# A change to a kernel

A Trainium2 kernel in Tile for eight cores. Each change is traced through the code before it is run; then its result is given, and at the end why.

## The inputs

From the reference program:

~~~python
D_MODEL = 1024
BATCH = 1
SEQ = 1024
DEPTH = 2
CHUNK = 64
Q_BLOCK = 128
RMS_EPS = 1e-6
ROPE_BASE = 10000.0
RET_HEADS = 8
RET_QK_DIM = D_MODEL // RET_HEADS
RET_V_DIM = 2 * RET_QK_DIM
RET_QK_WIDTH = RET_HEADS * RET_QK_DIM
RET_WIDTH = RET_HEADS * RET_V_DIM
RET_IN = 2 * RET_QK_WIDTH + 2 * RET_WIDTH
MLA_HEADS = 8
MLA_NOPE = 128
MLA_ROPE = 64
MLA_V = 128
MLA_WIDTH = MLA_HEADS * MLA_V
Q_LORA = 384
KV_LORA = 256
MLA_IN = Q_LORA + MLA_WIDTH
kernel_name = 'yoco_retention_mla_sandwich'
_drawn_inputs = setup_float32
def setup_float32(seed: int = 0) -> dict:
    key = jax.random.key(0)
    ks = jax.random.split(key, 20)
    n_a = DEPTH // 2
    n_b = DEPTH - n_a
    f32 = jnp.float32
    def w(k, shape, fan_in):
        return jax.random.normal(k, shape, f32) * (fan_in ** -0.5)
    def gain(k, shape):
        return 1.0 + 0.02 * jax.random.normal(k, shape, f32)
    return {
        'x': jax.random.normal(ks[0], (BATCH, SEQ, D_MODEL), f32),
        'g_pre_a': gain(ks[1], (n_a, D_MODEL)),
        'w_in_a': w(ks[2], (n_a, D_MODEL, RET_IN), D_MODEL),
        'gn_gain_a': gain(ks[3], (n_a, RET_WIDTH)),
        'w_out_a': w(ks[4], (n_a, RET_WIDTH, D_MODEL), RET_WIDTH),
        'g_post_a': gain(ks[5], (n_a, D_MODEL)),
        'g_kv': gain(ks[6], (D_MODEL,)),
        'w_kv_a': w(ks[7], (D_MODEL, KV_LORA + MLA_ROPE), D_MODEL),
        'g_kv_lat': gain(ks[8], (KV_LORA,)),
        'w_uk': w(ks[9], (KV_LORA, MLA_HEADS * MLA_NOPE), KV_LORA),
        'w_uv': w(ks[10], (KV_LORA, MLA_WIDTH), KV_LORA),
        'g_pre_b': gain(ks[11], (n_b, D_MODEL)),
        'w_in_b': w(ks[12], (n_b, D_MODEL, MLA_IN), D_MODEL),
        'g_q_lat': gain(ks[13], (n_b, Q_LORA)),
        'w_uq': w(ks[14], (n_b, Q_LORA, MLA_HEADS * (MLA_NOPE + MLA_ROPE)), Q_LORA),
        'w_out_b': w(ks[15], (n_b, MLA_WIDTH, D_MODEL), MLA_WIDTH),
        'g_post_b': gain(ks[16], (n_b, D_MODEL)),
    }
def setup_float32(seed=0):
    import zlib
    import numpy as np
    out = dict(_drawn_inputs(seed))
    spreads = {}
    factors = {'gn_gain_a': 3.107,
     'g_post_a': 2.823,
     'g_kv': 3.754,
     'g_kv_lat': 3.33,
     'g_pre_b': 3.41,
     'g_q_lat': 5.023,
     'g_post_b': 4.973}
    for name, (base, spread) in spreads.items():
        noise = np.random.default_rng([zlib.crc32(name.encode()), seed]).standard_normal(out[name].shape)
        drawn = base * np.exp(spread * noise) if base else spread * noise
        out[name] = __import__('jax').numpy.asarray(drawn.astype(out[name].dtype))
    for name, factor in factors.items():
        out[name] = (out[name] * factor).astype(out[name].dtype)
    return out
def setup_inputs():
    return {k: jnp.asarray(v).astype(jnp.bfloat16) for k, v in setup_float32(0).items()}
~~~

## The kernel

This version passes the check below.

~~~python
import numpy as np
import ml_dtypes
import concourse.bass as bass
from concourse import mybir
from concourse.kernels.custom_comms.mesh import (
    tile_mesh_alltoall_device,
)
from concourse.libnrt import (
    PhysicalAddress,
    get_dma_mask_from_physical,
    logical_to_physical_core_id,
)
F32 = mybir.dt.float32
BF = mybir.dt.bfloat16
F16 = mybir.dt.float16
ALU = mybir.AluOpType
ACT = mybir.ActivationFunctionType
AX = mybir.AxisListType
GROUPS = [list(range(8))]
EPS = 1e-6
def input_shard_spec():
    return {}
def _tables():
    S, P = 1024, 128
    pos = np.arange(S, dtype=np.float64)
    log_g = np.log(1.0 - np.exp2(-5.0 - np.arange(8, dtype=np.float64)))
    m = np.arange(P)[:, None]
    n = np.arange(P)[None, :]
    loc = np.arange(P) - 64.0
    qs = np.exp(log_g[:, None] * loc[None])[:, :, None]
    ks = np.exp(-log_g[:, None] * loc[None])[:, :, None] * 128.0 ** -0.5
    g128 = np.broadcast_to(np.exp(128.0 * log_g)[:, None, None], (8, P, 1))
    pad = np.zeros((8, P, 5))
    dm = np.where(m // 64 > n // 64, 0.0, 1.0)[None] * np.where(
        (m > n)[None], np.exp(2.0 * log_g[:, None, None] * (m - n)[None]), 1.0)
    inv = 10000.0 ** (-np.arange(32, dtype=np.float64) / 32)
    ang = pos[:, None] * inv[None]
    cos, sin = np.cos(ang), np.sin(ang)
    kcs = np.concatenate([cos, cos, sin, sin], 1).reshape(8, P, 128)
    qt = np.concatenate([cos, cos, -sin, sin], 1).reshape(8, P, 128).transpose(0, 2, 1)
    percore = np.concatenate([dm, kcs, qt], 2).astype(np.float32)
    scales = np.concatenate([qs, ks, g128, pad], 2).astype(np.float32)
    inv = 10000.0 ** (-np.arange(64, dtype=np.float64) / 64)
    ang = pos[:, None] * inv[None]
    rt = np.stack([np.cos(ang), np.sin(ang)], 1).reshape(8, P, 2, 64).transpose(1, 0, 2, 3)
    rt = np.ascontiguousarray(rt).astype(np.float16)
    ident = np.eye(P)
    msk = np.where((m // 64 < n // 64), -1e30, 0.0)
    cst = np.concatenate([ident, msk], 1).astype(ml_dtypes.bfloat16)
    return percore, scales, rt, cst, ident.astype(np.float16)
def gather0(tc, dsts, srcs):
    def phys(lg, node):
        return logical_to_physical_core_id(lg, node, trn_type="TRN2")
    route = get_dma_mask_from_physical
    with tc.collective(replica_groups=GROUPS, shared_outs=dsts, sems=len(dsts)) as cc:
        for arm in tc.SwitchCoreId([mybir.EngineType.Pool], n=256):
            rank = arm.logical % 8
            node = arm.node_id_4 & 1
            base = arm.logical - rank
            if rank:
                to = phys(base, node)
                pa = PhysicalAddress.from_phys(to)
                for d, s, sem in zip(dsts, srcs, cc.sems):
                    cc.remote_dma(d[:, rank - 1], s, remote_sem=sem, pid=pa.pnc, routing_id=pa.rid,
                                  dma_engine_mask=route(arm.pa.phys, to))
            else:
                cc.wait_entry_barrier(synchronizes=dsts)
                n = sum(bin(route(phys(base + r, node), arm.pa.phys)).count("1") for r in range(1, 8))
                for d, sem in zip(dsts, cc.sems):
                    cc.wait_inc(sem, n, acquire=[d])
def kernel(tc, ins, outs):
    nc = tc.nc
    out = outs[0]
    percore, scales, rt, cst, id16 = _tables()
    NPC = percore.shape[2]
    d_pc = nc.inline_tensor(percore, name="percore_tab")
    d_sc = nc.inline_tensor(scales, name="scale_tab")
    d_rt = nc.inline_tensor(rt, name="ret_rope_tab")
    d_cst = nc.inline_tensor(cst, name="ident_mask_tab")
    d_id = nc.inline_tensor(id16, name="ident_half_tab")
    pid = nc.sync.partition_id()
    wp_cm = tc.sbuf_pool(name="w", bufs=1)
    ap_cm = tc.sbuf_pool(name="act", bufs=2)
    sp_cm = tc.sbuf_pool(name="small", bufs=4)
    xp_cm = tc.sbuf_pool(name="xp", bufs=1)
    wp, ap_, sp, xp = wp_cm.__enter__(), ap_cm.__enter__(), sp_cm.__enter__(), xp_cm.__enter__()
    x2 = ins["x"][0]
    wia = ins["w_in_a"][0]
    xo = wp.tile([128, 1024], BF, name="xo")
    xs = [wp.tile([128, 1024], BF, name=f"x{j}", tag=f"x{j}") for j in range(8)]
    cstt = wp.tile([128, 256], BF, name="cstt")
    ident, mask = cstt[:, 0:128], cstt[:, 128:256]
    idh = wp.tile([128, 128], F16, name="idh")
    pc = wp.tile([128, NPC], F32, name="pc")
    psc = wp.tile([128, 8], F32, name="psc")
    rtt = wp.tile([128, 8, 2, 64], F16, name="rtt")
    gpa = wp.tile([128, 8], BF, name="gpa")
    wraw = [wp.tile([128, 4, 768], BF, name=f"wraw{k}", tag=f"wr{k}") for k in range(2)]
    def load_win(a, n):
        rows = wia[a * 128:(a + n) * 128, :].rearrange("(k p) c -> p k c", p=128)
        if n == 1:
            for lo, nb, b0, c in ((256, 3, 1, 256), (0, 6, 0, 128)):
                nc.sync.dma_start(
                    out=wraw[a // 4][:, a % 4, lo:lo + 2 * c].rearrange("p (b c) -> p b c", b=2),
                    in_=rows.rearrange("p k (b c) -> p (k b) c", b=nb)[:, b0:b0 + 2, bass.ds(pid * c, c)])
        else:
            for lo, src, c in ((256, 2048, 256), (512, 4096, 256), (0, 0, 128), (128, 1024, 128)):
                nc.sync.dma_start(out=wraw[a // 4][:, a % 4:a % 4 + n, lo:lo + c], in_=rows[:, :, src:src + 8 * c][:, :, bass.ds(pid * c, c)])
    def load_x(j, eng=nc.sync):
        eng.dma_start(out=xs[j][:], in_=x2[j * 128:(j + 1) * 128, :])
    nc.scalar.dma_start(out=cstt[:], in_=d_cst[:, :])
    load_x(0, nc.scalar)
    load_x(1, nc.scalar)
    g8 = wp.tile([8, 128], BF, name="g8")
    nc.scalar.dma_start(out=g8[:], in_=ins["g_pre_a"][0].rearrange("(k p) -> k p", p=128))
    for a, n in ((0, 1), (1, 1), (2, 2), (4, 3), (7, 1)):
        load_win(a, n)
    nc.sync.dma_start(out=psc[:], in_=d_sc[bass.ds(pid, 1)].squeeze(0))
    load_x(2)
    load_x(3)
    nc.sync.dma_start(out=idh[:], in_=d_id[:, :])
    nc.sync.dma_start(out=rtt[:], in_=d_rt[:, :, :, :])
    load_x(4)
    nc.sync.dma_start(out=pc[:], in_=d_pc[bass.ds(pid, 1)].squeeze(0))
    for j in range(5, 8):
        load_x(j)
    nc.sync.dma_start(out=xo[:], in_=x2[bass.ds(pid * 128, 128), :])
    gng = wp.tile([128, 2], BF, name="gng")
    gkv = wp.tile([128, 8], BF, name="gkv")
    gpb = wp.tile([128, 8], BF, name="gpb")
    gql = wp.tile([128, 3], BF, name="gql")
    gkl = wp.tile([128, 2], BF, name="gkl")
    gpoa = wp.tile([128, 1024], BF, name="gpoa")
    gpob = wp.tile([128, 1024], BF, name="gpob")
    with nc.allow_non_contiguous_dma(reason="gains by partition"):
        nc.sync.dma_start(out=gng[:], in_=ins["gn_gain_a"][0][bass.ds(pid * 256, 256)].rearrange("(k p) -> p k", p=128))
    with nc.allow_non_contiguous_dma(reason="gains by partition"):
        nc.sync.dma_start(out=gkv[:], in_=ins["g_kv"].rearrange("(k p) -> p k", p=128))
        nc.sync.dma_start(out=gpb[:], in_=ins["g_pre_b"][0].rearrange("(k p) -> p k", p=128))
    wka = wp.tile([128, 8, 320], BF, name="wka")
    nc.sync.dma_start(out=wka[:], in_=ins["w_kv_a"].rearrange("(k p) c -> p k c", p=128))
    wib3 = ins["w_in_b"][0].rearrange("(k p) c -> p k c", p=128)
    wibq = wp.tile([128, 8, 384], BF, name="wibq")
    nc.sync.dma_start(out=wibq[:], in_=wib3[:, :, 0:384])
    wuq = wp.tile([128, 3, 8, 192], BF, name="wuq")
    nc.sync.dma_start(out=wuq[:], in_=ins["w_uq"][0].rearrange("(k p) (h c) -> p k h c", p=128, h=8))
    woa = [xp.tile([128, 4, 1024], BF, name=f"woa{k}") for k in range(4)]
    for k in range(4):
        nc.sync.dma_start(out=woa[k][:], in_=ins["w_out_a"][0][k * 512:(k + 1) * 512, :].rearrange("(k p) c -> p k c", p=128))
    with nc.allow_non_contiguous_dma(reason="gains by partition"):
        nc.sync.dma_start(out=gql[:], in_=ins["g_q_lat"][0].rearrange("(k p) -> p k", p=128))
        nc.sync.dma_start(out=gkl[:], in_=ins["g_kv_lat"].rearrange("(k p) -> p k", p=128))
    nc.sync.dma_start(out=gpoa[:], in_=ins["g_post_a"][0:1, :].to_broadcast([128, 1024]))
    wibg = wp.tile([128, 8, 1024], BF, name="wibg")
    wuk, wuv, wob = [], [], []
    def late_loads():
        for nm, lst, base in (("w_uk", wuk, 0), ("w_uv", wuv, 1)):
            t = wp.tile([128, 2, 1024], BF, name=nm, tag=f"wr{base}")
            nc.sync.dma_start(out=t[:], in_=ins[nm].rearrange("(a p) c -> p a c", p=128))
            lst.extend([t[:, 0, :], t[:, 1, :]])
    def later_loads(after):
        for a in range(2):
            hold(nc.sync.dma_start(out=wibg[:, 4 * a:4 * a + 4, :], in_=wib3[:, 4 * a:4 * a + 4, 384:1408]), after)
        for h in range(8):
            t = wp.tile([128, 1024], BF, name=f"wob{h}", tag=f"x{h}")
            d = nc.sync.dma_start(out=t[:], in_=ins["w_out_b"][0][h * 128:(h + 1) * 128, :])
            hold(d, after)
            wob.append(t)
        d = nc.sync.dma_start(out=gpob[:], in_=ins["g_post_b"][0:1, :].to_broadcast([128, 1024]))
        hold(d, after)
    def hold(d, after):
        tc.add_manual_dep(d.ins, after.ins.name, mybir.DependencyInfo(mybir.DependencyClass.Sync, mybir.DependencyReason.DATA), reason="load after exchange")
    neghalf = wp.tile([128, 8], F32, name="neghalf")
    nc.gpsimd.memset(neghalf[:], -0.5)
    def rsqrt(o, i):
        return nc.gpsimd.tensor_tensor(out=o, in0=i, in1=neghalf[:, 0:1], op=ALU.pow)
    def rsqrt_of(o, i, c, tag, op=ALU.add):
        m = sp.tile([128, 1], F32, name="m" + tag)
        if op == ALU.add and not isinstance(c, float):
            nc.gpsimd.tensor_tensor(out=m[:], in0=i, in1=c, op=op)
        else:
            nc.gpsimd.tensor_scalar(out=m[:], in0=i, scalar1=c, scalar2=None, op0=op)
        return rsqrt(o, m[:])
    gnf = wp.tile([128, 2], F32, name="gnf")
    r8 = wp.tile([128, 8], F32, name="r8")
    sq8 = wp.tile([128, 8], F32, name="sq8")
    sk8 = wp.tile([128, 8], F32, name="sk8")
    rh8 = wp.tile([128, 8], F32, name="rh8")
    ss8 = wp.tile([128, 8], F32, name="ss8")
    ms8 = wp.tile([128, 8], F32, name="ms8")
    ms4 = wp.tile([128, 8], F32, name="ms4")
    def stats(j0, j1):
        c = slice(j0, j1)
        for j in range(j0, j1):
            junk = ap_.tile([128, 1024], BF, name="junk", bufs=1)
            if j in (2, 3):
                nc.vector.scalar_tensor_tensor(out=junk[:], in0=xs[j][:], scalar=1.0, in1=xs[j][:], op0=ALU.mult, op1=ALU.mult, accum_out=ss8[:, j:j + 1])
            else:
                nc.scalar.activation(out=junk[:], in_=xs[j][:], func=ACT.Square, accum_out=ss8[:, j:j + 1])
        nc.vector.tensor_scalar(out=ms8[:, c], in0=ss8[:, c], scalar1=1.0 / 1024, scalar2=EPS, op0=ALU.mult, op1=ALU.add)
        nc.gpsimd.tensor_tensor(out=r8[:, c], in0=ms8[:, c], in1=neghalf[:, c], op=ALU.pow)
        nc.vector.tensor_scalar(out=sq8[:, c], in0=r8[:, c], scalar1=psc[:, 0:1], scalar2=None, op0=ALU.mult)
        nc.vector.tensor_scalar(out=sk8[:, c], in0=r8[:, c], scalar1=psc[:, 1:2], scalar2=None, op0=ALU.mult)
        nc.vector.tensor_scalar(out=ms4[:, c], in0=ms8[:, c], scalar1=4.0, scalar2=None, op0=ALU.mult)
        nc.vector.tensor_scalar(out=rh8[:, c], in0=r8[:, c], scalar1=0.5, scalar2=None, op0=ALU.mult)
    win = [xp.tile([128, 768], F16, name=f"win{k}") for k in range(8)]
    ysend = wp.tile([128, 8, 256], F16, name="ysend")
    yin = wp.tile([128, 8, 256], F16, name="yin")
    ps_cm = tc.psum_pool(name="ps", bufs=1)
    pp = ps_cm.__enter__()
    BUFS = {"A": 2, "B": 1, "C": 2, "D": 1, "E": 1, "F": 1}
    def bank(shape, dt, name, tag):
        return pp.tile(shape, dt, name=name, tag=tag, bufs=BUFS[tag])
    if True:
        xT, pqk, pvg, ev, Rs = {}, {}, {}, {}, {}
        def transposes(j):
            p = bank([128, 8, 128], BF, "xTp", "C")
            for k in range(8):
                mm = nc.tensor.transpose(p[:, k, :], xs[j][:, k * 128:(k + 1) * 128], ident)
            xT[j] = xp.tile([128, 8, 128], BF, name=f"xT{j % 4}", tag=f"xT{j % 4}")
            (nc.scalar.copy if j >= 5 else nc.vector.tensor_copy)(out=xT[j][:], in_=p[:])
            return mm
        def alloc(j):
            pqk[j] = bank([128, 256], F32, "pqk", "E" if j == 1 else "B")
            pvg[j] = bank([128, 512], F32, "pvg", "A")
        def project(j, k, part):
            if part >= 2:
                c = slice(256 * (part - 2), 256 * (part - 1))
                return nc.tensor.matmul(pvg[j][:, c], lhsT=xT[j][:, k, :], rhs=win[k][:, 256 * (part - 1):256 * part], start=(k == 0), stop=(k == 7))
            if part == 0:
                return nc.tensor.matmul(pqk[j][:], lhsT=xT[j][:, k, :], rhs=win[k][:, 0:256], start=(k == 0), stop=(k == 7))
            else:
                nc.tensor.matmul(pvg[j][:], lhsT=xT[j][:, k, :], rhs=win[k][:, 256:768], start=(k == 0), stop=(k == 7))
        qrs = {}
        def evac(j):
            if j < 2:
                evac_vg(j)
                evac_qk(j)
            else:
                evac_qk(j)
                evac_vg(j)
        def evac_qk(j):
            qk = ap_.tile([128, 2, 2, 64], F16, name="qk")
            nc.scalar.activation(out=qk[:, 0].rearrange("p a b -> p (a b)"), in_=pqk[j][:, 0:128], func=ACT.Copy, scale=sq8[:, j:j + 1])
            nc.scalar.activation(out=qk[:, 1].rearrange("p a b -> p (a b)"), in_=pqk[j][:, 128:256], func=ACT.Copy, scale=sk8[:, j:j + 1])
            evac_rope(j, qk)
        def evac_vg(j):
            v = ap_.tile([128, 256], F16, name="v", bufs=4)
            nc.scalar.activation(out=v[:], in_=pvg[j][:, 0:256], func=ACT.Copy, scale=r8[:, j:j + 1])
            th = ap_.tile([128, 256], F16, name="th")
            nc.scalar.activation(out=th[:], in_=pvg[j][:, 256:512], func=ACT.Tanh, scale=rh8[:, j:j + 1])
            u = ap_.tile([128, 256], F32, name="u", bufs=4)
            nc.vector.scalar_tensor_tensor(out=u[:], in0=th[:], scalar=1.0, in1=pvg[j][:, 256:512], op0=ALU.add, op1=ALU.mult)
            ev[j] = (v, u)
        def evac_rope(j, qk):
            t1 = ap_.tile([128, 2, 2, 64], F16, name="t1")
            t2 = ap_.tile([128, 2, 2, 64], F16, name="t2")
            qr = ap_.tile([128, 2, 2, 64], F16, name="qr", bufs=4)
            cosb = rtt[:, j, 0:1, :].to_broadcast([128, 4, 64])
            sinb = rtt[:, j, 1:2, :].to_broadcast([128, 4, 64])
            f4 = "p a b c -> p (a b) c"
            nc.vector.tensor_tensor(out=t1[:].rearrange(f4), in0=qk[:].rearrange(f4), in1=cosb, op=ALU.mult)
            nc.vector.tensor_tensor(out=t2[:].rearrange(f4), in0=qk[:].rearrange(f4), in1=sinb, op=ALU.mult)
            nc.vector.tensor_tensor(out=qr[:, :, 0], in0=t1[:, :, 0], in1=t2[:, :, 1], op=ALU.subtract)
            nc.vector.tensor_tensor(out=qr[:, :, 1], in0=t1[:, :, 1], in1=t2[:, :, 0], op=ALU.add)
            qrs[j] = qr
        ph = {}
        def phase1(j):
            qr = qrs[j]
            qkTp = bank([128, 2, 128], F16, "qkTp", "C")
            for a in range(2):
                nc.tensor.transpose(qkTp[:, a, :], qr[:, a].rearrange("p a b -> p (a b)"), idh[:])
            qkT = ap_.tile([128, 2, 128], F16, name="qkT")
            (nc.scalar.copy if j >= 5 else nc.vector.tensor_copy)(out=qkT[:], in_=qkTp[:])
            ph[j] = qkT
        def phase1b(j):
            (v, u), qr = ev[j], qrs[j]
            qkT = ph[j]
            sT = bank([128, 128], F32, "sT", "D" if j < 7 else "B")
            mm = nc.tensor.matmul(sT[:], lhsT=qkT[:, 1, :], rhs=qkT[:, 0, :], start=True, stop=True)
            if j < 7:
                R = bank([128, 256], F32, "R", "F")
                if j > 0:
                    nc.tensor.matmul(R[:], lhsT=idh[:], rhs=Rs[j][:], start=True, stop=False)
                nc.tensor.matmul(R[:], lhsT=qr[:, 1].rearrange("p a b -> p (a b)"), rhs=v[:], start=(j == 0), stop=True)
                Rs[j + 1] = ap_.tile([128, 256], F16, name="Rsb")
                nc.scalar.activation(out=Rs[j + 1][:], in_=R[:], func=ACT.Copy, scale=psc[:, 2:3])
            PT = ap_.tile([128, 128], F16, name="PT")
            nc.vector.tensor_tensor(out=PT[:], in0=sT[:], in1=pc[:, 0:128], op=ALU.mult)
            ph[j] = (qkT, PT)
            return mm
        def phase2(j):
            v, u = ev[j]
            qkT, PT = ph[j]
            O = bank([128, 256], F32, "O", "E" if j < 7 else "A")
            if j > 0:
                nc.tensor.matmul(O[:], lhsT=qkT[:, 0, :], rhs=Rs[j][:], start=True, stop=False)
            mm = nc.tensor.matmul(O[:], lhsT=PT[:], rhs=v[:], start=(j == 0), stop=True)
            st = sp.tile([128, 6], F32, name="st")
            nc.vector.bn_stats(out=st[:], in_=O[:])
            mv = sp.tile([128, 2], F32, name="mv")
            nc.vector.bn_aggr(out=mv[:], in_=st[:])
            ve = sp.tile([128, 1], F32, name="ve")
            nc.vector.tensor_scalar(out=ve[:], in0=mv[:, 1:2], scalar1=EPS, scalar2=ms4[:, j:j + 1], op0=ALU.add, op1=ALU.mult)
            rs = sp.tile([128, 1], F32, name="rs")
            pw = rsqrt(rs[:], ve[:])
            def fold(eng, i):
                w_, g_ = ((wka, gkv), (wibq, gpb))[i // 8]
                k = i % 8
                return eng.tensor_scalar(out=w_[:].bitcast(F16)[:, k, :], in0=w_[:, k, :], scalar1=g_[:, k:k + 1], scalar2=None, op0=ALU.mult)
            if 1 <= j < 5:
                for i in range(3):
                    hold(fold(nc.gpsimd, 4 * (j - 1) + i) if j < 4 or i < 2 else fold(nc.vector, 14), pw)
                hold(fold(nc.vector, 4 * (j - 1) + 3), pw)
            z1 = ap_.tile([128, 256], F32, name="z1")
            nc.vector.scalar_tensor_tensor(out=z1[:], in0=O[:], scalar=mv[:, 0:1], in1=u[:], op0=ALU.subtract, op1=ALU.mult)
            ph[j] = (z1, rs)
            return mm
        def phase3(j):
            z1, rs = ph[j]
            z = ap_.tile([128, 256], F16, name="z")
            zs[j] = nc.scalar.activation(out=z[:], in_=z1[:], func=ACT.Copy, scale=rs[:])
            yTp = bank([128, 2, 128], F16, "yTp", "C")
            for a in range(2):
                mm = nc.tensor.transpose(yTp[:, a, :], z[:, a * 128:(a + 1) * 128], idh[:])
            if 3 <= j < 6:
                for a in range(2):
                    nc.scalar.activation(out=ysend[:, j, a * 128:(a + 1) * 128], in_=yTp[:, a, :], func=ACT.Copy, scale=gnf[:, a:a + 1])
                return mm
            nc.vector.tensor_tensor(out=ysend[:, j, :].rearrange("p (a n) -> p a n", a=2), in0=yTp[:], in1=gng[:].unsqueeze(2).to_broadcast([128, 2, 128]), op=ALU.mult)
            return mm
        wla, wlb = wka[:].bitcast(F16), wibq[:].bitcast(F16)
        aq = xp.tile([128, 384], F32, name="aq")
        ak = xp.tile([128, 320], F32, name="ak")
        sx = sp.tile([128, 1], F32, name="sx")
        xoT = xp.tile([128, 8, 128], BF, name="xoT")
        def x_transposes():
            p = bank([128, 8, 128], BF, "xoTp", "C")
            for k in range(8):
                nc.tensor.transpose(p[:, k, :], xo[:, k * 128:(k + 1) * 128], ident)
            nc.scalar.copy(out=xoT[:], in_=p[:])
            junk = ap_.tile([128, 1024], BF, name="junk", bufs=1)
            nc.scalar.activation(out=junk[:], in_=xo[:], func=ACT.Square, accum_out=sx[:])
        zs = {}
        xmm = [(n, wl, acc, k) for n, wl, acc in ((320, wla, ak), (384, wlb, aq)) for k in range(8)]
        xps = {}
        def x_part(count, after):
            for i in range(count):
                n, wl, acc, k = xmm.pop(0)
                if k == 0:
                    xps[n] = bank([128, n], F32, "pa", "F" if n == 320 else "D")
                mm = nc.tensor.matmul(xps[n][:], lhsT=xoT[:, k, :], rhs=wl[:, k, :], start=(k == 0), stop=(k == 7))
                if i == 0:
                    hold(mm, after)
                xps["last"] = mm
                if k == 7:
                    hold(nc.scalar.copy(out=acc[:], in_=xps[n][:]), zs[7])
        wqr = wp.tile([128, 3, 8, 128], BF, name="wqr")
        warm = wp.tile([128, 512], BF, name="warm")
        nc.vector.memset(warm[:], 0.0)
        pwarm = bank([128, 512], F32, "pwarm", "F")
        def warmers(n, after=None, w=512):
            pwarm = bank([128, 512], F32, "pwarm", "F")
            for i in range(n):
                mm = nc.tensor.matmul(pwarm[:, 0:w], lhsT=warm[:, 0:128], rhs=warm[:, 0:w], start=True, stop=True)
                if i == 0 and after is not None:
                    hold(mm, after)
        warmers(7)
        transposes(0)
        tr = transposes(1)
        pg8 = bank([128, 8], BF, "pg8", "D")
        nc.tensor.transpose(pg8[:], g8[:], ident[0:8, 0:8])
        nc.vector.tensor_copy(out=gpa[:], in_=pg8[:])
        warmers(4, tr)
        stats(0, 2)
        alloc(0)
        alloc(1)
        for k in range(8):
            nc.vector.tensor_scalar(out=win[k][:], in0=wraw[k // 4][:, k % 4, :], scalar1=gpa[:, k:k + 1], scalar2=None, op0=ALU.mult)
            for j in range(2):
                project(j, k, 1)
                mm = project(j, k, 0)
            if k < 3:
                warmers(2, mm, 256)
        transposes(2)
        stats(2, 4)
        transposes(3)
        evac(0)
        def late(j):
            if j == 3:
                late_loads()
                for a in range(3):
                    nc.vector.tensor_copy(out=wqr[:, a, :, 0:64], in_=wuq[:, a, :, 128:192])
                    nc.vector.tensor_copy(out=wqr[:, a, :, 64:96], in_=wuq[:, a, :, 160:192])
                    nc.vector.tensor_copy(out=wqr[:, a, :, 96:128], in_=wuq[:, a, :, 128:160])
            if j == 2:
                x_transposes()
        def proj(j, part):
            for k in range(8):
                project(j, k, part)
        for j in range(5):
            phase1(j)
            evac(j + 1)
            alloc(j + 2)
            proj(j + 2, 1)
            phase1b(j)
            if j == 1:
                nc.vector.tensor_copy(out=gnf[:], in_=gng[:])
            if j in (0, 1):
                stats(2 * j + 4, 2 * j + 6)
            proj(j + 2, 0)
            phase2(j)
            if j > 0:
                phase3(j - 1)
            if j + 4 < 8:
                transposes(j + 4)
            late(j)
        phase1(5)
        evac(6)
        alloc(7)
        proj(7, 0)
        phase1b(5)
        proj(7, 2)
        evac_qk(7)
        phase2(5)
        phase1(6)
        phase3(4)
        proj(7, 3)
        phase1(7)
        phase1b(6)
        phase2(6)
        evac_vg(7)
        phase1b(7)
        phase3(5)
        phase3(6)
        last = phase2(7)
        mm7 = phase3(7)
        x_part(5, last)
        x_part(11, mm7)
        warmers(11, xps["last"], 256)
    tile_mesh_alltoall_device(tc, yin[:], ysend[:], replica_groups=GROUPS)
    gf = wp.tile([128, 5], F32, name="gf")
    nc.vector.tensor_copy(out=gf[:, 0:3], in_=gql[:])
    nc.vector.tensor_copy(out=gf[:, 3:5], in_=gkl[:])
    ones = wp.tile([128, 128], F16, name="ones")
    nc.gpsimd.memset(ones[:], 1.0)
    tT = xp.tile([128, 8, 128], F16, name="tT", tag="xT0")
    h1 = wp.tile([128, 1024], F16, name="h1")
    def quarters(mm, gain, tag, each=None):
        s4 = sp.tile([128, 3, 4], F32, name="s4" + tag)
        t = []
        for qd in range(4):
            c = slice(qd * 256, (qd + 1) * 256)
            py = bank([128, 256], F32, "py", "AABD"[qd])
            mm(py, c)
            tt = ap_.tile([128, 256], F16, name="tt" + tag, bufs=4)
            jk = ap_.tile([128, 512], BF, name="jk")
            def squares():
                nc.scalar.activation(out=jk[:, 0:256], in_=py[:], func=ACT.Square, scale=1.0 / 32, accum_out=s4[:, 0, qd:qd + 1])
            if each is None:
                squares()
            nc.vector.tensor_tensor(out=tt[:], in0=py[:], in1=gain[:, c], op=ALU.mult)
            if each is not None:
                squares()
            t.append(tt)
            if each is not None:
                each(qd, c, tt, s4)
        return t, s4
    def y_scale(ssum, tag):
        r2 = sp.tile([128, 1], F32, name="r" + tag)
        rsqrt_of(r2[:], ssum, EPS, "2" + tag)
        return r2
    def residual(t, r2, res, dst, after=None):
        for qd in range(4):
            c = slice(qd * 256, (qd + 1) * 256)
            i = nc.vector.scalar_tensor_tensor(out=dst[:, c], in0=t[qd][:], scalar=r2[:], in1=res[:, c], op0=ALU.mult, op1=ALU.add)
            if after is not None:
                hold(i, after)
    wgh = wibg[:].bitcast(F16)
    def mm_a(py, c):
        for kt in range(16):
            mm = nc.tensor.matmul(py[:], lhsT=yin[:, kt // 2, (kt % 2) * 128:(kt % 2 + 1) * 128],
                                  rhs=woa[kt // 4][:, kt % 4, c], start=(kt == 0), stop=(kt == 15))
            if not wob:
                later_loads(mm)
    plq = bank([128, 384], F32, "plq", "E")
    plk = bank([128, 320], F32, "plk", "F")
    last_lat = []
    def lat_part(qd, c, tt, s4):
        p = bank([128, 2, 128], F16, "tTp", "C")
        for a in range(2):
            nc.tensor.transpose(p[:, a, :], tt[:, a * 128:(a + 1) * 128], idh[:])
        k2 = slice(2 * qd, 2 * qd + 2)
        nc.vector.tensor_copy(out=tT[:, k2, :], in_=p[:])
        for pl, wl in ((plq, wlb), (plk, wla)):
            for k in (2 * qd, 2 * qd + 1):
                last_lat.append(nc.tensor.matmul(pl[:], lhsT=tT[:, k, :], rhs=wl[:, k, :], start=(k == 0), stop=(k == 7)))
        jk = ap_.tile([128, 512], BF, name="jk")
        nc.scalar.activation(out=jk[:, 0:256], in_=tt[:], func=ACT.Square, scale=(EPS / 1024) ** 0.5, accum_out=s4[:, 1, qd:qd + 1])
        if qd < 2:
            for k in range(4 * qd, 4 * qd + 4):
                nc.vector.tensor_scalar(out=wgh[:, k, :], in0=wibg[:, k, :], scalar1=gpb[:, k:k + 1], scalar2=None, op0=ALU.mult)
        jv = ap_.tile([128, 256], BF, name="jv")
        nc.vector.scalar_tensor_tensor(out=jv[:], in0=tt[:], scalar=2 * EPS / 1024, in1=xo[:, c], op0=ALU.mult, op1=ALU.mult, accum_out=s4[:, 2, qd:qd + 1])
    t, s4 = quarters(mm_a, gpoa, "a", lat_part)
    s1 = sp.tile([128, 3], F32, name="s1a")
    nc.vector.reduce_sum(out=s1[:, 0:1], in_=s4[:, 0, :], axis=AX.X)
    r2 = y_scale(s1[:, 0:1], "a")
    nc.vector.reduce_sum(out=s1[:, 1:3], in_=s4[:, 1:3, :], axis=AX.X)
    sxe = sp.tile([128, 1], F32, name="sxe")
    nc.vector.tensor_scalar(out=sxe[:], in0=sx[:], scalar1=EPS / 1024, scalar2=EPS * EPS, op0=ALU.mult, op1=ALU.add)
    lk = ap_.tile([128, 320], F16, name="lk", bufs=1)
    lq = ap_.tile([128, 384], F16, name="lq", bufs=1)
    lq_i = nc.vector.scalar_tensor_tensor(out=lq[:], in0=plq[:], scalar=r2[:], in1=aq[:], op0=ALU.mult, op1=ALU.add)
    lk_i = nc.vector.scalar_tensor_tensor(out=lk[:], in0=plk[:], scalar=r2[:], in1=ak[:], op0=ALU.mult, op1=ALU.add)
    e1 = sp.tile([128, 1], F32, name="e1")
    nc.gpsimd.tensor_scalar(out=e1[:], in0=s1[:, 1:2], scalar1=r2[:], scalar2=s1[:, 2:3], op0=ALU.mult, op1=ALU.add)
    em = sp.tile([128, 1], F32, name="em")
    nc.gpsimd.tensor_scalar(out=em[:], in0=e1[:], scalar1=r2[:], scalar2=sxe[:], op0=ALU.mult, op1=ALU.add)
    def keep_warm(n, after):
        p = bank([128, 256], F32, "pwarm", "B")
        for i in range(n):
            mm = nc.tensor.matmul(p[:], lhsT=warm[:, 0:128], rhs=warm[:, 0:256], start=True, stop=True)
            if i == 0:
                hold(mm, after)
    lat = wp.tile([128, 6, 128], F16, name="lat")
    def norm_scale(src, n, tag):
        jk = ap_.tile([128, 512], BF, name="jk")
        s2 = sp.tile([128, 1], F32, name="s" + tag)
        nc.scalar.activation(out=jk[:, 0:n], in_=src, func=ACT.Square, scale=n ** -0.5, accum_out=s2[:])
        r = sp.tile([128, 1], F32, name="r" + tag)
        return r, rsqrt_of(r[:], s2[:], em[:], "v" + tag)
    def diag(r, tag, after=None):
        dg = ap_.tile([128, 128], F16, name="dg" + tag, bufs=1)
        i = nc.vector.tensor_scalar(out=dg[:], in0=idh[:], scalar1=r[:], scalar2=None, op0=ALU.mult)
        if after is not None:
            hold(i, after)
        return dg
    def transposed(src, n, a0, g0, tag, dg=None, after=None):
        p = bank([128, n // 128, 128], F16 if dg is None else F32, "p" + tag, "C")
        for a in range(n // 128):
            if dg is None:
                mm = nc.tensor.transpose(p[:, a, :], src[:, a * 128:(a + 1) * 128], idh[:])
            else:
                mm = nc.tensor.matmul(p[:, a, :], lhsT=src[:, a * 128:(a + 1) * 128], rhs=dg[:], start=True, stop=True)
                hold(mm, after)
        if dg is None:
            i = nc.vector.tensor_tensor(out=lat[:, a0:a0 + n // 128, :], in0=p[:], in1=gf[:, g0:g0 + n // 128].unsqueeze(2).to_broadcast([128, n // 128, 128]), op=ALU.mult)
        else:
            for a in range(n // 128):
                i = nc.scalar.activation(out=lat[:, a0 + a, :], in_=p[:, a, :], func=ACT.Copy, scale=gf[:, g0 + a:g0 + a + 1])
        return mm, i
    keep_warm(3, last_lat[-1])
    rq, pwq = norm_scale(lq[:], 384, "q")
    mm, ev_k = transposed(lk[:, 0:256], 256, 0, 3, "k")
    rk, pwk = norm_scale(lk[:, 0:256], 256, "k")
    kr = ap_.tile([128, 64], F16, name="kr")
    a1 = ap_.tile([128, 64], F32, name="a1")
    a2 = ap_.tile([128, 64], F32, name="a2")
    hold(nc.vector.tensor_tensor(out=a1[:], in0=lk[:, 256:320], in1=pc[:, 128:192], op=ALU.mult), ev_k)
    hold(nc.vector.tensor_tensor(out=a2[:], in0=lk[:, 256:320], in1=pc[:, 192:256], op=ALU.mult), ev_k)
    nc.vector.tensor_tensor(out=kr[:, 0:32], in0=a1[:, 0:32], in1=a2[:, 32:64], op=ALU.subtract)
    nc.vector.tensor_tensor(out=kr[:, 32:64], in0=a1[:, 32:64], in1=a2[:, 0:32], op=ALU.add)
    r1 = sp.tile([128, 1], F32, name="r1")
    hold(rsqrt_of(r1[:], em[:], 1.0 / EPS, "1", ALU.mult), pwk)
    xp_cm.__exit__(None, None, None)
    lp_cm = tc.sbuf_pool(name="lp", bufs=1, reuse_waits="tile")
    lp = lp_cm.__enter__()
    u2 = lp.tile([128, 8, 128], F16, name="u2")
    ks = lp.tile([128, 8, 2, 128], F16, name="ks")
    ki = lp.tile([128, 8, 2, 128], F16, name="ki")
    qst = lp.tile([128, 2, 8, 128], F16, name="qs")
    qit = lp.tile([128, 2, 8, 128], F16, name="qi")
    qs2, qi = [qst[:, a] for a in range(2)], [qit[:, a] for a in range(2)]
    vs = lp.tile([128, 8, 128], F16, name="vs")
    vi = lp.tile([128, 8, 128], F16, name="vi")
    os_ = lp.tile([128, 8, 128], F16, name="os_")
    oi = lp.tile([128, 8, 128], F16, name="oi")
    every = [t[:].rearrange("p r a n -> p (r a n)").bitcast(BF)[:, 0:1792].rearrange("p (r c) -> p r c", r=7) for t in (ks, qst, ki, qit)]
    dgq = diag(rq, "q")
    dgk = diag(rk, "k")
    rbp = bank([128, 128], F32, "rb", "C")
    rb_mm = nc.tensor.matmul(rbp[:], lhsT=ones[:], rhs=dgk[:], start=True, stop=True)
    rbk = ap_.tile([128, 128], F32, name="rbk", bufs=1)
    rb_done = nc.vector.tensor_copy(out=rbk[:], in_=rbp[:])
    pk = []
    for hf in range(2):
        pk.append(bank([128, 4, 128], F32, "pk", "A"))
        for h in range(4):
            for a in range(2):
                mm = nc.tensor.matmul(pk[hf][:, h, :], lhsT=wuk[a][:, (hf * 4 + h) * 128:(hf * 4 + h + 1) * 128], rhs=lat[:, a, :], start=(a == 0), stop=(a == 1))
        if hf == 0:
            mm, ev_lat = transposed(lq[:], 384, 3, 0, "q", dgq, mm)
    hold(rb_mm, mm)
    lat_mm = rb_mm
    def v_part(hf, tag, after):
        pv = bank([128, 4, 128], F32, "pv", tag)
        for a in range(2):
            v_mm = nc.tensor.matmul(pv[:], lhsT=lat[:, a, :], rhs=wuv[a][:, hf * 512:(hf + 1) * 512], start=(a == 0), stop=(a == 1))
            hold(v_mm, after)
        return v_mm, nc.scalar.activation(out=vs[:, hf * 4:hf * 4 + 4, :], in_=pv[:], func=ACT.Copy, scale=rk[:])
    def k_evac(hf):
        h4 = slice(hf * 4, hf * 4 + 4)
        return nc.vector.tensor_tensor(out=ks[:, h4, 0, :], in0=pk[hf][:], in1=rbk[:].unsqueeze(1).to_broadcast([128, 4, 128]), op=ALU.mult)
    i = k_evac(0)
    dr1 = diag(r1, "1", i)
    krp = bank([128, 128], F32, "krp", "C")
    for a in range(2):
        hold(nc.tensor.matmul(krp[a * 64:(a + 1) * 64, :], lhsT=kr[:], rhs=dr1[:], start=True, stop=True), rb_mm)
    hold(k_evac(1), i)
    nc.scalar.copy(out=lat[:, 2, :], in_=krp[:])
    kv_done = nc.vector.tensor_copy(out=ks[:, :, 1, :], in_=lat[:, 2:3, :].to_broadcast([128, 8, 128]))
    for slot, tags, wt in ((1, "EB", wqr), (0, "FD", wuq)):
        for hf in range(2):
            h4 = slice(hf * 4, hf * 4 + 4)
            pq = bank([128, 4, 128], F32, "pq", tags[hf])
            for h in range(4):
                for a in range(3):
                    qm = nc.tensor.matmul(pq[:, h, :], lhsT=wt[:, a, hf * 4 + h, 0:128], rhs=lat[:, 3 + a, :], start=(a == 0), stop=(a == 2))
            if slot:
                rope_i = nc.vector.tensor_tensor(out=qs2[1][:, h4], in0=pq[:], in1=pc[:, 256:384].unsqueeze(1).to_broadcast([128, 4, 128]), op=ALU.mult)
            else:
                ev_q = (nc.vector.tensor_copy if hf else nc.scalar.copy)(out=qs2[0][:, h4], in_=pq[:])
    v_mm, i = v_part(0, "A", qm)
    v_mm, i = v_part(1, "A", qm)
    pairs = [(ki[:].rearrange("p r a n -> p r (a n)"), ks[:].rearrange("p r a n -> p r (a n)")), (qi[1], qs2[1]), (qi[0], qs2[0]), (vi[:], vs[:])]
    with tc.collective(replica_groups=GROUPS, shared_outs=[d for d, _ in pairs], sems=4) as cc:
        incs = [cc.remote_dma_broadcast_einops(d, a, remote_sem=sem, rearrange="R P S F -> S P R F") for (d, a), sem in zip(pairs, cc.sems)]
        for (d, _), sem, inc in zip(pairs, cc.sems, incs):
            cc.wait_inc(sem, inc, acquire=[d])
    dr12 = ap_.tile([128, 128], F16, name="dr12", bufs=1)
    hold(nc.vector.tensor_scalar(out=dr12[:], in0=idh[:], scalar1=r1[:], scalar2=r2[:], op0=ALU.mult, op1=ALU.mult), kv_done)
    hn = wp.tile([128, 8, 128], F16, name="hn")
    for hf in range(2):
        k4 = slice(hf * 4, hf * 4 + 4)
        hnp = bank([128, 4, 128], F32, "hnp", "C")
        for k in range(4):
            kk = hf * 4 + k
            hold(nc.tensor.matmul(hnp[:, k, :], lhsT=xo[:, kk * 128:(kk + 1) * 128], rhs=dr1[:], start=True, stop=False), v_mm)
            hn_mm = nc.tensor.matmul(hnp[:, k, :], lhsT=t[kk // 2][:, (kk % 2) * 128:(kk % 2 + 1) * 128], rhs=dr12[:], start=False, stop=True)
        hn_i = (nc.vector.tensor_copy if hf else nc.scalar.copy)(out=hn[:, k4], in_=hnp[:])
    residual(t, r2, xo, h1, rope_i)
    def gate(h, tag, after):
        pg = bank([128, 128], F32, "pg", tag)
        for k in range(8):
            mm = nc.tensor.matmul(pg[:], lhsT=wgh[:, k, h * 128:(h + 1) * 128], rhs=hn[:, k, :], start=(k == 0), stop=(k == 7))
            if k == 0:
                hold(mm, after)
        th2 = ap_.tile([128, 128], F16, name="th2")
        nc.scalar.activation(out=th2[:], in_=pg[:], func=ACT.Tanh, scale=0.5)
        nc.vector.scalar_tensor_tensor(out=u2[:, h], in0=th2[:], scalar=1.0, in1=pg[:], op0=ALU.add, op1=ALU.mult)
    SC = 192.0 ** -0.5
    negone = wp.tile([128, 1], F32, name="negone")
    nc.vector.memset(negone[:], -1.0)
    nb = no = 0
    sct, ptt = {}, {}
    def scores(j):
        nonlocal nb
        if j == 0:
            return scores01()
        blocks = []
        m2 = sp.tile([128, 2], F32, name="mx2")
        for b in range(0, j + 1, 4):
            e = min(b + 4, j + 1)
            sc = bank([128, 4, 128], F32, "sc", "ABAD"[nb % 4])
            nb += 1
            last = e == j + 1
            nc.tensor.matmul(sc[:, 0:e - b, :], lhsT=qi[0][:, j, :], rhs=ki[:, b:e, 0, :], start=True, stop=False)
            nc.tensor.matmul(sc[:, 0:e - b, :], lhsT=qi[1][:, j, :], rhs=ki[:, b:e, 1, :], start=False, stop=not last)
            if last:
                mm = nc.tensor.matmul(sc[:, j - b, :], lhsT=ident, rhs=mask, start=False, stop=True)
            nc.vector.reduce_max(out=m2[:, b // 4:b // 4 + 1], in_=sc[:, 0:e - b, :], axis=AX.XY)
            blocks.append((b, e, sc))
        nm = sp.tile([128, 1], F32, name="nm")
        if len(blocks) == 2:
            nc.vector.tensor_scalar(out=nm[:], in0=m2[:, 0:1], scalar1=m2[:, 1:2], scalar2=-SC, op0=ALU.max, op1=ALU.mult)
        else:
            nc.vector.tensor_scalar(out=nm[:], in0=m2[:, 0:1], scalar1=-SC, scalar2=None, op0=ALU.mult)
        sct[j] = (blocks, nm)
        return mm
    def scores01():
        nonlocal nb
        sc = bank([128, 4, 128], F32, "sc", "ABAD"[nb % 4])
        nb += 1
        m2 = sp.tile([128, 2], F32, name="mx2")
        for j, b in ((0, 0), (1, 1)):
            nc.tensor.matmul(sc[:, b:b + j + 1, :], lhsT=qi[0][:, j, :], rhs=ki[:, 0:j + 1, 0, :], start=True, stop=False)
            nc.tensor.matmul(sc[:, b:b + j + 1, :], lhsT=qi[1][:, j, :], rhs=ki[:, 0:j + 1, 1, :], start=False, stop=False)
            mm = nc.tensor.matmul(sc[:, b + j, :], lhsT=ident, rhs=mask, start=False, stop=True)
        for j, b in ((0, 0), (1, 1)):
            nc.vector.reduce_max(out=m2[:, j:j + 1], in_=sc[:, b:b + j + 1, :], axis=AX.XY)
        nm = sp.tile([128, 2], F32, name="nm2")
        nc.vector.tensor_scalar(out=nm[:], in0=m2[:], scalar1=-SC, scalar2=None, op0=ALU.mult)
        sct[0] = (sc, nm)
        return mm
    def softmax01():
        sc, nm = sct[0]
        sm = sp.tile([128, 2], F32, name="sm")
        Pt = ap_.tile([128, 8, 128], F16, name="Pt", bufs=3)
        ri = sp.tile([128, 2], F32, name="ri2")
        for j, b in ((0, 0), (1, 1)):
            nc.scalar.activation(out=Pt[:, b:b + j + 1, :], in_=sc[:, b:b + j + 1, :], func=ACT.Exp, scale=SC, bias=nm[:, j:j + 1], accum_out=sm[:, j:j + 1])
        nc.vector.reciprocal(out=ri[:], in_=sm[:])
        for j, b in ((0, 0), (1, 1)):
            nc.vector.tensor_scalar(out=Pt[:, b:b + j + 1, :], in0=Pt[:, b:b + j + 1, :], scalar1=ri[:, j:j + 1], scalar2=0.5, op0=ALU.mult, op1=ALU.mult)
        ptt[0] = ([(0, 3, sc)], Pt, None)
    def softmax(j):
        if j == 0:
            return softmax01()
        blocks, nm = sct[j]
        sm = sp.tile([128, 2], F32, name="sm")
        Pt = ap_.tile([128, 8, 128], F16, name="Pt", bufs=3)
        for b, e, sc in blocks:
            nc.scalar.activation(out=Pt[:, b:e, :], in_=sc[:, 0:e - b, :], func=ACT.Exp, scale=SC, bias=nm[:], accum_out=sm[:, b // 4:b // 4 + 1])
        ri = sp.tile([128, 1], F32, name="ri")
        if len(blocks) == 2:
            s1 = sp.tile([128, 1], F32, name="s1")
            nc.gpsimd.tensor_tensor(out=s1[:], in0=sm[:, 0:1], in1=sm[:, 1:2], op=ALU.add)
            nc.gpsimd.tensor_tensor(out=ri[:], in0=s1[:], in1=negone[:], op=ALU.pow)
        else:
            nc.vector.reciprocal(out=ri[:], in_=sm[:, 0:1])
        if j < 3:
            nc.vector.tensor_scalar(out=Pt[:, 0:j + 1, :], in0=Pt[:, 0:j + 1, :], scalar1=ri[:], scalar2=0.5, op0=ALU.mult, op1=ALU.mult)
            ptt[j] = (blocks, Pt, None)
            return
        dp = ap_.tile([128, 128], F16, name="dp")
        nc.gpsimd.tensor_scalar(out=dp[:], in0=idh[:], scalar1=ri[:], scalar2=0.5, op0=ALU.mult, op1=ALU.mult)
        ptt[j] = (blocks, Pt, dp)
    def transp(j):
        blocks, Pt, dp = ptt[j]
        PTs = ap_.tile([128, 8, 128], F16, name="PTs")
        for b, e, _ in blocks:
            ptp = bank([128, 4, 128], F16, "ptp", "C")
            for i in range(b, e):
                mm = nc.tensor.transpose(ptp[:, i - b, :], Pt[:, i, :], idh[:])
            (nc.scalar.copy if b and j < 7 else nc.vector.tensor_copy)(out=PTs[:, b:e], in_=ptp[:, 0:e - b])
        ptt[j] = (PTs, dp)
        return mm
    def values(j):
        nonlocal no
        PTs, dp = ptt[j]
        oT = bank([128, 2, 128], F32, "oT", "FE"[no % 2])
        no += 1
        if j == 0:
            for d, b, e in ((0, 0, 1), (1, 1, 3)):
                for i in range(b, e):
                    mm = nc.tensor.matmul(oT[:, d, :], lhsT=vi[:, i - b, :], rhs=PTs[:, i, :], start=(i == b), stop=(i == e - 1))
            nc.scalar.copy(out=os_[:, 0:2, :], in_=oT[:])
            return mm
        if j >= 3:
            nc.tensor.matmul(oT[:, 1, :], lhsT=ones[:], rhs=dp[:], start=True, stop=True)
        for i in range(j + 1):
            mm = nc.tensor.matmul(oT[:, 0, :], lhsT=vi[:, i, :], rhs=PTs[:, i, :], start=(i == 0), stop=(i == j))
        if j >= 3:
            ob = ap_.tile([128, 2, 128], F32, name="ob")
            nc.scalar.copy(out=ob[:], in_=oT[:])
            nc.gpsimd.tensor_tensor(out=os_[:, j, :], in0=ob[:, 0, :], in1=ob[:, 1, :], op=ALU.mult)
        else:
            nc.scalar.copy(out=os_[:, j, :], in_=oT[:, 0, :])
        return mm
    for h in range(2):
        gate(h, "EF"[h], hn_mm)
    order = [0, 3, 7, 6, 5, 4, 2]
    NT = len(order)
    scores(order[0])
    last_s = scores(order[1])
    softmax(order[0])
    gate(2, "E", last_s)
    for n in range(NT + 1):
        if n + 2 < NT:
            scores(order[n + 2])
        if n + 1 < NT:
            softmax(order[n + 1])
        if n < NT:
            last_o = transp(order[n])
        if n > 0:
            last_o = values(order[n - 1])
        if n in (3, 5):
            gate(3 + (n > 3), "C", last_o)
    for h in (5, 6, 7):
        gate(h, "ABA"[h - 5], last_o)
    keep_warm(6, last_o)
    tile_mesh_alltoall_device(tc, oi[:], os_[:], replica_groups=GROUPS)
    res = wp.tile([128, 1024], BF, name="res")
    yT = ap_.tile([128, 8, 128], F16, name="yT", bufs=1)
    for hf in range(2):
        h4 = slice(hf * 4, hf * 4 + 4)
        nc.vector.tensor_tensor(out=yT[:, h4], in0=oi[:, h4], in1=u2[:, h4], op=ALU.mult)
    def mm_b(py, c):
        for h in range(8):
            nc.tensor.matmul(py[:], lhsT=yT[:, h, :], rhs=wob[h][:, c], start=(h == 0), stop=(h == 7))
    t, s4 = quarters(mm_b, gpob, "z")
    s1 = sp.tile([128, 1], F32, name="s1z")
    nc.vector.reduce_sum(out=s1[:], in_=s4[:, 0, :], axis=AX.X)
    residual(t, y_scale(s1[:], "z"), h1, res)
    qs = [slice(qd * 256, (qd + 1) * 256) for qd in range(4)]
    gather0(tc, every, [res[:, c] for c in qs])
    for hf in range(2):
        hc = slice(hf * 512, (hf + 1) * 512)
        nc.scalar.dma_start(out=out[0][0:128, hc], in_=res[:, hc])
    for qd, c in enumerate(qs):
        nc.sync.dma_start(out=out[0][128:1024, c].rearrange("(r p) f -> p r f", p=128), in_=every[qd])
    for cm in (ps_cm, lp_cm, sp_cm, ap_cm, wp_cm):
        cm.__exit__(None, None, None)
~~~

## The check

Each version is built for the chip and then run in the instruction-level simulator with its race detector on. The run must end, and the outputs must be finite and agree with the reference within bounds. A version can fail by a data race, a semaphore race, a deadlock, NaN or inf, wrong values, a read of memory that it has not written, or a refusal by the build. The simulator fills memory that was never written with NaN and refuses most reads of bytes that still belong to an earlier tile. Tile gives a tile its slot at its first write; tiles of one tag take their slots in the order in which the code first writes them, while other ready work may be reordered; a deadlock over slots is found when the kernel is built.

## Change 1, to the kernel above

~~~diff
--- before.py
+++ after.py
@@ -470,8 +470,8 @@
         r2 = sp.tile([128, 1], F32, name="r" + tag)
         rsqrt_of(r2[:], ssum, EPS, "2" + tag)
         return r2
-    def residual(t, r2, res, dst, after=None):
-        for qd in range(4):
+    def residual(t, r2, res, dst, after=None, qds=range(4)):
+        for qd in qds:
             c = slice(qd * 256, (qd + 1) * 256)
             i = nc.vector.scalar_tensor_tensor(out=dst[:, c], in0=t[qd][:], scalar=r2[:], in1=res[:, c], op0=ALU.mult, op1=ALU.add)
             if after is not None:
@@ -551,6 +551,7 @@
                 i = nc.scalar.activation(out=lat[:, a0 + a, :], in_=p[:, a, :], func=ACT.Copy, scale=gf[:, g0 + a:g0 + a + 1])
         return mm, i
     keep_warm(3, last_lat[-1])
+    keep_warm(4, last_lat[-1])
     rq, pwq = norm_scale(lq[:], 384, "q")
     mm, ev_k = transposed(lk[:, 0:256], 256, 0, 3, "k")
     rk, pwk = norm_scale(lk[:, 0:256], 256, "k")
@@ -588,8 +589,12 @@
         pk.append(bank([128, 4, 128], F32, "pk", "A"))
         for h in range(4):
             for a in range(2):
-                mm = nc.tensor.matmul(pk[hf][:, h, :], lhsT=wuk[a][:, (hf * 4 + h) * 128:(hf * 4 + h + 1) * 128], rhs=lat[:, a, :], start=(a == 0), stop=(a == 1))
+                m = nc.tensor.matmul(pk[hf][:, h, :], lhsT=wuk[a][:, (hf * 4 + h) * 128:(hf * 4 + h + 1) * 128], rhs=lat[:, a, :], start=(a == 0), stop=(a == 1))
+                if hf == 1:
+                    hold(m, mm)
+        mm = m
         if hf == 0:
+            keep_warm(1, mm)
             mm, ev_lat = transposed(lq[:], 384, 3, 0, "q", dgq, mm)
     hold(rb_mm, mm)
     lat_mm = rb_mm
@@ -598,7 +603,10 @@
         for a in range(2):
             v_mm = nc.tensor.matmul(pv[:], lhsT=lat[:, a, :], rhs=wuv[a][:, hf * 512:(hf + 1) * 512], start=(a == 0), stop=(a == 1))
             hold(v_mm, after)
-        return v_mm, nc.scalar.activation(out=vs[:, hf * 4:hf * 4 + 4, :], in_=pv[:], func=ACT.Copy, scale=rk[:])
+        vh = vs[:, hf * 4:hf * 4 + 4, :]
+        if hf:
+            return v_mm, nc.vector.tensor_scalar(out=vh, in0=pv[:], scalar1=rk[:], scalar2=None, op0=ALU.mult)
+        return v_mm, nc.scalar.activation(out=vh, in_=pv[:], func=ACT.Copy, scale=rk[:])
     def k_evac(hf):
         h4 = slice(hf * 4, hf * 4 + 4)
         return nc.vector.tensor_tensor(out=ks[:, h4, 0, :], in0=pk[hf][:], in1=rbk[:].unsqueeze(1).to_broadcast([128, 4, 128]), op=ALU.mult)
@@ -620,7 +628,7 @@
             if slot:
                 rope_i = nc.vector.tensor_tensor(out=qs2[1][:, h4], in0=pq[:], in1=pc[:, 256:384].unsqueeze(1).to_broadcast([128, 4, 128]), op=ALU.mult)
             else:
-                ev_q = (nc.vector.tensor_copy if hf else nc.scalar.copy)(out=qs2[0][:, h4], in_=pq[:])
+                ev_q = nc.scalar.copy(out=qs2[0][:, h4], in_=pq[:])
     v_mm, i = v_part(0, "A", qm)
     v_mm, i = v_part(1, "A", qm)
     pairs = [(ki[:].rearrange("p r a n -> p r (a n)"), ks[:].rearrange("p r a n -> p r (a n)")), (qi[1], qs2[1]), (qi[0], qs2[0]), (vi[:], vs[:])]
@@ -639,7 +647,8 @@
             hold(nc.tensor.matmul(hnp[:, k, :], lhsT=xo[:, kk * 128:(kk + 1) * 128], rhs=dr1[:], start=True, stop=False), v_mm)
             hn_mm = nc.tensor.matmul(hnp[:, k, :], lhsT=t[kk // 2][:, (kk % 2) * 128:(kk % 2 + 1) * 128], rhs=dr12[:], start=False, stop=True)
         hn_i = (nc.vector.tensor_copy if hf else nc.scalar.copy)(out=hn[:, k4], in_=hnp[:])
-    residual(t, r2, xo, h1, rope_i)
+    residual(t, r2, xo, h1, rope_i, (0, 1))
+    ra = (t, r2, xo, h1)
     def gate(h, tag, after):
         pg = bank([128, 128], F32, "pg", tag)
         for k in range(8):
@@ -780,6 +789,7 @@
     for h in (5, 6, 7):
         gate(h, "ABA"[h - 5], last_o)
     keep_warm(6, last_o)
+    residual(*ra, last_o, (2, 3))
     tile_mesh_alltoall_device(tc, oi[:], os_[:], replica_groups=GROUPS)
     res = wp.tile([128, 1024], BF, name="res")
     yT = ap_.tile([128, 8, 128], F16, name="yT", bufs=1)
~~~

### Trace

1. Hunks, in order.
 - `residual` gains `qds=range(4)`; no buffer changes.
 - `keep_warm(4, last_lat[-1])` adds a second `pwarm` tile, tag B (one slot).
 - In the `pk` loop the matmul result becomes `m`. For `hf == 1` each `m` is held behind `mm`, `mm = m` follows the loops, and `keep_warm(1, mm)` is added for `hf == 0`. Tags touched: A, B and, through `transposed`, C.
 - `v_part(1)` evacuates on VectorE with `tensor_scalar` from `pv` into `vs[:, 4:8, :]`.
 - `ev_q` for `hf == 1` moves to ScalarE.
 - The first `residual` covers columns 0:512 and `ra` saves the operands; a second call after the attention covers 512:1024.

2. `residual` signature. The z call `residual(t, y_scale(s1[:], "z"), h1, res)` leaves `after=None` and all four quarters. `residual(t, r2, xo, h1, rope_i, (0, 1))` binds `qds=(0, 1)`. `residual(*ra, last_o, (2, 3))` expands to t, r2, xo, h1, then `after=last_o`, `qds=(2, 3)`. Every name binds to its intended parameter.

3. Does the extra tag-B tile block anything? B has one slot. Before it come `py` of quarter 2 (read by `squares()` and by the multiply into `tt`) and the `pwarm` of `keep_warm(3, ...)`. The 4-matmul tile needs only the 3 earlier matmuls finished, and its hold is on `last_lat[-1]`, already emitted. It writes `p[:]`, [128, 256] F32 = 1 KiB, within one 2 KiB bank. `warm` was zeroed by `nc.vector.memset(warm[:], 0.0)`. The one-matmul tile follows it, held on the last `pk[0]` matmul; the next B tile is `pq` in slot 1, `hf == 1`, later in code. By itself B forms a chain running forward.

4. The `pk` loop by hand, `hf = 0`. `pk[0]` takes tag A. For h = 0..3 and a = 0, 1 there are eight matmuls into [128, 4, 128] F32 = 2 KiB, with no hold. `mm = m` is the h=3, a=1 matmul. Then `keep_warm(1, mm)`, then `mm, ev_lat = transposed(lq[:], 384, 3, 0, "q", dgq, mm)`: three matmuls against `dgq` into a tag-C tile [128, 3, 128] F32 (1.5 KiB), each held behind `pk[0]`'s last. Call the last of these Q2; `mm` is now Q2.

5. `hf = 1`. `pk[1]` takes the other A slot. All eight matmuls run `hold(m, mm)` with `mm` = Q2, since `mm` is not reassigned inside the h and a loops. So `pk[1]`'s first matmul waits for Q2. Afterwards `mm = m` is `pk[1]`'s last matmul, P15.

6. What then waits on P15? `hold(rb_mm, mm)` makes `rb_mm` wait for P15, as before. `rb_mm` is `nc.tensor.matmul(rbp[:], lhsT=ones[:], rhs=dgk[:], ...)`, written in the code before the whole `pk` loop. It is the first write of `rbp`, tag C.

7. The question is whether tag C orders `rbp` against the q tile. Tag C has two slots. Its first writes in code order here are: the k transpose in `transposed(lk[:, 0:256], ..., "k")`, then `rb_mm` for `rbp`, then the q matmuls for the q tile, then `krp`. Tiles of one tag are first written in the order in which the code writes them. So the q tile's first write, Q0, comes only after `rb_mm`, even if a slot is free; the hold on `rb_mm` does not move `rbp` behind the q tile in that order.

8. Before the change: `rb_mm` waits for P15, and P15 waits only for `wuk`, `lat[:, 0:2, :]` and its A slot, so the order is `pk[0]`, `pk[1]`, `rb_mm`, Q0..Q2. No edge ran from `pk[1]` back to Q2, and the chain ended.

9. After the change: Q0 waits for `rb_mm` (tag-C order), `rb_mm` waits for P15 (`hold(rb_mm, mm)`), P15 waits for Q2 (`hold(m, mm)`), and Q2 writes the tile whose first write is Q0. The loop closes: `rb_mm` → P15 → Q2 → Q0 → `rb_mm`. All four are TensorE work on every core, with no data-dependent branch. Could another release break it? Freeing the k tile's slot by its evacuation (`ev_k`) only makes a second slot available; it does not change the order of first writes. Adding the B warmers does not enter the cycle. The finding is a scheduling deadlock that the build should detect.

10. Remaining places. `nc.vector.tensor_scalar(out=vh, in0=pv[:], scalar1=rk[:], ...)` has one PSUM tensor input and a [128, 1] F32 scalar, an F16 SBUF output: legal, as VectorE reads PSUM and the Trainium skill excludes pointer scalars from the one-PSUM-tensor limit. `vs[:, 0:4]` and `vs[:, 4:8]` are disjoint, and the broadcast of `vs[:]` depends on both by Tile's access tracking.

11. `nc.scalar.copy(out=qs2[0][:, h4], in_=pq[:])` reads tag D's bank from ScalarE, which may read PSUM. Values are unchanged.

12. Late residual: are `tt` quarters 2 and 3 still intact? They are tag `tta`, bufs 4, and the z pass uses `ttz`, so no tile of that tag follows. `r2` is the small tile `ra`; `y_scale` later makes `rz`. `xo` has its own tag and no later writer. `h1[:, 512:1024]` is written by the second call, before the z residual reads it in code order, so Tile orders the read. The hold is on `last_o`, a matmul already emitted. The Python name `t` is rebound only after `ra` has captured the list.

13. Weighing: the space, operand and value checks close. The one fault is the cycle of step 9, independent of timing and met when the kernel is scheduled. It rests on tag C's first-write order between `rbp` and the q tile; if that order were not enforced with a free slot, the intended order `pk[0]`, q, `pk[1]`, `rb_mm` would run. The forecast is a deadlock found at build.

Verdict before the run: it deadlocks (chance of passing: 14 in 100).

### Result

The version deadlocked.

~~~text
concourse.bass_interp.DeadlockException: Deadlock detected!
Core 0, ins I-1239, InstMatmult from kernel.py::584 deadlocked waiting for instruction I-1268, InstMatmult from kernel.py::592 to start in instruction I-1239
Core 0, ins I-1241, InstTensorCopy from kernel.py::586 deadlocked waiting for instruction I-1239, InstMatmult from kernel.py::584 to complete in instruction I-1241
Core 0, ins I-1254, InstMatmult from kernel.py::545 deadlocked waiting for instruction I-1239, InstMatmult from kernel.py::584 to start in instruction I-1254
Core 0, ins I-1255, InstMatmult from kernel.py::545 deadlocked waiting for instruction I-1254, InstMatmult from kernel.py::545 to start in instruction I-1255
Core 0, ins I-1255, InstMatmult from kernel.py::545 deadlocked waiting for instruction I-1239, InstMatmult from kernel.py::584 to start in instruction I-1255
Core 0, ins I-1256, InstMatmult from kernel.py::545 deadlocked waiting for instruction I-1255, InstMatmult from kernel.py::545 to start in instruction I-1256
Core 0, ins I-1257, InstActivation from kernel.py::551 deadlocked waiting for instruction I-1255, InstMatmult from kernel.py::545 to complete in instruction I-1257
Core 0, ins I-1257, InstActivation from kernel.py::551 deadlocked waiting for instruction I-1254, InstMatmult from /
~~~

## Trying a fix

Step 9 found it: I-1239 (line 584) is rb_mm, waiting for I-1268 (line 592), likely P15. I-1254 to I-1256 (line 545) are Q0 to Q2, stuck behind I-1239. The message is cut. The repair writes rbp after the q tile.

~~~diff
--- before.py
+++ after.py
@@ -581,8 +581,4 @@
     dgq = diag(rq, "q")
     dgk = diag(rk, "k")
-    rbp = bank([128, 128], F32, "rb", "C")
-    rb_mm = nc.tensor.matmul(rbp[:], lhsT=ones[:], rhs=dgk[:], start=True, stop=True)
-    rbk = ap_.tile([128, 128], F32, name="rbk", bufs=1)
-    rb_done = nc.vector.tensor_copy(out=rbk[:], in_=rbp[:])
     pk = []
     for hf in range(2):
@@ -597,5 +593,9 @@
             keep_warm(1, mm)
             mm, ev_lat = transposed(lq[:], 384, 3, 0, "q", dgq, mm)
+    rbp = bank([128, 128], F32, "rb", "C")
+    rb_mm = nc.tensor.matmul(rbp[:], lhsT=ones[:], rhs=dgk[:], start=True, stop=True)
     hold(rb_mm, mm)
+    rbk = ap_.tile([128, 128], F32, name="rbk", bufs=1)
+    rb_done = nc.vector.tensor_copy(out=rbk[:], in_=rbp[:])
     lat_mm = rb_mm
     def v_part(hf, tag, after):
~~~

Tag C is now first written by the k tile, the q tile, rbp and krp, so every hold runs forward: pk[0], Q2, P15, rb_mm. No tile or byte is added, and rbk is still written before k_evac reads it. rbp needs only the k tile's slot, and krp needs a free slot, the q tile's or rbp's, and the evacuation of neither waits for anything later. A second fault in the late residual or the new holds remains possible but unlikely. Chance of passing: 90 in 100.

The patched version passed the check.

The run confirms that writing `rbp` below the loop, after the q tile, cures the fault; the patched version was not run on a chip. It keeps all of the change, with no hold added or dropped; `rb_mm` already waited for the last `pk[1]` matmul. The try's "likely P15" is settled by `hold(rb_mm, mm)`. The printed lines do not show `pk[1]` waiting for the last q matmul; that link is read from `hold(m, mm)` in the code. The late `residual` and the added `keep_warm` calls passed together; no run tested them alone.

## Why change 1 failed

Tiles of one tag are first written in code order, even where a slot is free. The rule comes from the check's stated rules. With `rb_mm` above the loop, the q tile had to follow `rbp` in tag "C", while the new `hold(m, mm)` put `pk[1]`, and so `rb_mm`, behind q. In the passing kernel `pk[1]` waited for no q matmul, so the chain ended.

On a chip. The build stops while the instructions are being ordered, so no program exists and nothing reaches a chip.

The trace in hindsight. Step 9 decided it, with the tag order of step 7 and the eight holds of step 5; all three hold. Step 13's open doubt, whether the first-write order would be enforced "with a free slot", is settled by the message, in which the first q matmul waits for `rb_mm` to start, and by the pass once `rbp` came later in the code. The late `residual` and the VectorE evacuation in `v_part(1)`, from steps 12 and 10, remain in the patched version, which passed in the simulator.

To carry over. When a new hold makes some work wait for an instruction that writes a tile of some tag, list that tag's first writes in code order and check whether the first write of an earlier tile in that list waits, directly or through other instructions, for the newly held work.
